# A change to a kernel

A Trainium2 kernel in Tile. Each change is traced through the code before it is run; then its result is given, and at the end why.

## The inputs

From the reference program:

~~~python
D_MODEL = 1024
BATCH = 1
SEQ = 128
DEPTH = 1
DEC_BATCH = 1
DEC_SEQ = 128
PAST_LEN = 128
GRID_W = 64
D_INNER = 2 * D_MODEL
HEAD_DIM = 64
N_HEADS = D_INNER // HEAD_DIM
N_GROUPS = 8
HEADS_PER_GROUP = N_HEADS // N_GROUPS
D_STATE = 128
SSM_CONV = 5
CHUNK = 128
D_XBC = D_INNER + 2 * N_GROUPS * D_STATE
D_CONF = D_MODEL
CONF_KERNEL = 31
N_EXPERTS = 32
TOP_K = 4
D_EXPERT = D_MODEL
SWIGLU_LIMIT = 7.0
SWIGLU_ALPHA = 1.702
D_IN_PROJ = D_INNER + D_XBC + 2 * N_HEADS + 2 * D_CONF + 2 * D_MODEL
EPS = 1e-6
kernel_name = "hybrid_ssd_conformer_moe_diffusion_step"
~~~

The reference program's inputs, by name, type and shape:

~~~text
x_prompt: float32 [1, 128, 1024]
x_sample: float32 [1, 128, 1024]
state_ssm: float32 [1, 1, 2, 32, 64, 128]
c: float32 [1, 1024]
c_ctx: float32 [1024]
w_ada: float32 [1, 1024, 6144]
b_ada: float32 [1, 6144]
norm_mix: float32 [1, 1024]
norm_ffn: float32 [1, 1024]
w_in: float32 [1, 1024, 10304]
ssm_conv_w: float32 [1, 5, 4096]
ssm_conv_b: float32 [1, 4096]
dt_bias: float32 [1, 2, 32]
a_log: float32 [1, 2, 32]
d_skip: float32 [1, 32]
ssm_norm_w: float32 [1, 2048]
w_ssd_out: float32 [1, 2048, 1024]
conf_dw_w: float32 [1, 31, 1024]
conf_dw_b: float32 [1, 1024]
conf_ln_w: float32 [1, 1024]
conf_ln_b: float32 [1, 1024]
w_conf_out: float32 [1, 1024, 1024]
b_conf_out: float32 [1, 1024]
b_gate: float32 [1, 2048]
w_o: float32 [1, 1024, 1024]
w_router: float32 [1, 1024, 32]
b_router: float32 [1, 32]
w_gu: float32 [1, 32, 1024, 2048]
b_gu: float32 [1, 32, 2048]
w_down: float32 [1, 32, 1024, 1024]
b_down: float32 [1, 32, 1024]
norm_final: float32 [1024]
~~~

## The kernel

This version passes the check below. Parts that the changes do not touch are left out, as marked.

~~~python
from contextlib import ExitStack
import numpy as np
import concourse.bass as bass
import concourse.tile as tile
from concourse import mybir
from concourse._compat import with_exitstack
F32 = mybir.dt.float32
F32R = mybir.dt.float32r
BF16 = mybir.dt.bfloat16
I32 = mybir.dt.int32
U32 = mybir.dt.uint32
AF = mybir.ActivationFunctionType
ALU = mybir.AluOpType
PSUM = bass.MemoryType.PSUM
P = 128
D = 1024
KC = D // P
T = 256
NG = 8
NE = 32
TOPK = 4
CAP = 64
OVER = 32
SPLIT_G = 1000
CONV_LAG = 4
EPS = 1e-6
_SEGS = [("conv_w", 160), ("conv_b", 32), ("dw_b", 8), ("ln_w", 8), ("ln_b", 8),
         ("b_conf", 8), ("b_gate", 16), ("ssm_nw", 16), ("norm_mix", 8), ("norm_ffn", 8),
         ("b_ada", 48), ("d_skip", 16), ("norm_final", 8)]
# ... lines 30 to 36 left out
IMW = 314
SEG0, SEG1, SEGSTEP = 15, 158, 79
NOUT = 286
@with_exitstack
def hybrid_step(ctx, tc, A):
    nc = tc.nc
    V, S, G, PE = nc.vector, nc.scalar, nc.gpsimd, nc.tensor
    con = ctx.enter_context(tc.tile_pool(name="con", bufs=1))
    wk = ctx.enter_context(tc.tile_pool(name="wk", bufs=1))
# ... lines 46 to 54 stand in the diff
    def bank(tag, name, bufs):
        return ps.tile([P, 512], F32, name=name, tag=tag, bufs=bufs)
    def piece(tag, name, src, shape, pool=None):
        t = (pool or big).tile(shape, F32, name=name, tag=tag)
        nc.sync.dma_start(t, src)
        return t
    cT = s1.tile([P, KC, 32], F32, name="cT", tag="m40", bufs=2)
    nc.sync.dma_start(cT, A["c_pack"])
    xn = keep.tile([P, KC, T], F32, name="xn", tag="xn", bufs=1)
    S.dma_start(xn, A["x_pack"])
    prm = con.tile([P, NPRM], F32, name="prm")
    S.dma_start(prm, A["prm"])
# ... lines 67 to 69 left out
    w_r = con.tile([P, KC, NE], F32, name="w_r")
    b_r = con.tile([1, NE], F32, name="b_r")
    def col(name, j, n=1):
        return prm[:, COL[name] + j:COL[name] + j + n]
    ada_w = A["w_ada"].rearrange("l (k p) n -> p (l k) n", p=P)
    nring = [0]
    def ring():
        t = f"r{nring[0] % 2}"
# ... lines 78 to 84 stand in the diff
            nc.sync.dma_start(t[:, k], ada_w[:, k, i * 512:(i + 1) * 512])
        return t
    jp = s1.tile([P, P], I32, name="jp", tag="bt", bufs=1)
    G.iota(jp, pattern=[[1, P]], base=0, channel_multiplier=-1)
    ident = con.tile([P, P], F32, name="ident")
    V.tensor_scalar(ident, jp, 0.0, None, op0=ALU.is_equal)
    m_ge = mc.tile([P, P], F32, name="m_ge")
    V.tensor_scalar(m_ge, jp, 0.0, None, op0=ALU.is_ge)
    m_le = mc.tile([P, P], F32, name="m_le")
    V.tensor_scalar(m_le, jp, 0.0, None, op0=ALU.is_le)
    r_gt = mc.tile([P, P], F32R, name="r_gt")
    V.tensor_scalar(r_gt, jp, 0.0, None, op0=ALU.is_gt)
    r_lt = mc.tile([P, P], F32R, name="r_lt")
    V.tensor_scalar(r_lt, jp, 0.0, None, op0=ALU.is_lt)
    iof = con.tile([P, CAP], F32, name="iof")
    G.iota(iof, pattern=[[1, CAP]], base=0, channel_multiplier=0, allow_small_or_imprecise_dtypes=True)
    ones = con.tile([P, P], F32, name="ones")
    V.memset(ones, 1.0)
    b_gt = con.tile([P, P], BF16, name="b_gt")
    V.tensor_scalar(b_gt, jp, 0.0, None, op0=ALU.is_gt)
    b_one = con.tile([P, P], BF16, name="b_one")
    V.memset(b_one, 1.0)
    sel3 = con.tile([96, NE], BF16, name="sel3")
    for i in range(3):
        V.tensor_copy(sel3[32 * i:32 * i + 32, :], ident[32 * i:32 * i + 32, 32 * i:32 * i + 32])
    m_cv = mc.tile([P, NE], F32, name="m_cv")
    for i in range(4):
        V.tensor_scalar(m_cv[32 * i:32 * i + 32, :], ident[32 * i:32 * i + 32, 32 * i:32 * i + 32], 0.5, None, op0=ALU.mult)
    mhalf = con.tile([P, 2], F32, name="mhalf")
    V.memset(mhalf, -0.5)
    selp = mc.tile([P, 2], F32, name="selp")
    V.tensor_add(selp, ident[:, 0:2], ident[:, 32:34])
    V.tensor_add(selp, selp, ident[:, 64:66])
    V.tensor_add(selp, selp, ident[:, 96:98])
    def rstd_of(sums, scale, eps, name, n=2):
        v = wk.tile([P, n], F32, name=name + "v", tag="rv", bufs=2)
        V.tensor_scalar(v, sums, scale, eps, op0=ALU.mult, op1=ALU.add)
        r = wk.tile([P, n], F32, name=name, tag="rr", bufs=2)
        G.tensor_tensor(r, v, mhalf[:, 0:n], ALU.pow)
        return r
    def bcast_rows(out, cols):
        for s in range(2):
            PE.transpose(out[:, s * P:(s + 1) * P], cols[:, s:s + 1].to_broadcast([P, P]), ident)
    def col_sums(out, sq, k, last):
        for s in range(2):
            PE.matmul(out[:, s:s + 1], sq[:, s * P:(s + 1) * P], ones[:, 0:1],
                      start=(k == 0 and s == 0), stop=last, skip_group_check=True)
    th = s1.tile([P, KC, 32], F32, name="th", tag="m41", bufs=2)
    S.activation(th, cT, AF.Tanh, scale=0.5)
    sc_ = mc.tile([P, KC, 32], F32, name="sc_")
    V.scalar_tensor_tensor(sc_, th, 1.0, cT, op0=ALU.add, op1=ALU.mult)
    V.tensor_scalar(sc_, sc_, 0.5, None, op0=ALU.mult)
    mod = con.tile([P, 48, 2], F32, name="mod")
    def do_ada(i, w):
        pm = bank("A", f"pm{i}", 2)
        for r in range(2):
            for j in range(4):
                PE.matmul(pm[32 * j:32 * j + 32, :], sc_[:, 4 * r + j, :], w[:, 4 * r + j, :],
                          start=(r == 0), stop=(r == 1), skip_group_check=True)
        sb = wk.tile([P, 512], F32, name=f"modr{i}", tag="modr", bufs=1)
        S.copy(sb, pm)
        pc = bank("D" if i < 4 else "E", f"pc{i}", 1)
        for b in range(4):
            PE.matmul(pc[:, 2 * b:2 * b + 2], sb[:, b * P:(b + 1) * P], selp, start=True, stop=True)
        V.tensor_tensor(mod[:, 4 * i:4 * i + 4, :], pc[:, 0:8].rearrange("p (b s) -> p b s", s=2),
                        col("b_ada", 4 * i, 4).unsqueeze(2).to_broadcast([P, 4, 2]), ALU.add)
    ada = {i: load_ada(i) for i in range(4)}
    nc.sync.dma_start(w_dt, A["w_dt"])
    nc.sync.dma_start(hcol, A["head_cols"])
    nc.sync.dma_start(w_cd, A["conv_pack"])
# ... lines 155 to 157 left out
    for k in range(KC):
        sq = wk.tile([P, T], F32, name=f"sqx{k}", tag="mj", bufs=2)
        S.activation(sq, xn[:, k, :], AF.Square)
        col_sums(st0, sq, k, k == KC - 1)
    r0 = rstd_of(st0[:, 0:2], 1.0 / D, EPS, "r0")
    rb0 = bank("E", "rb0", 1)
    bcast_rows(rb0, r0)
    for h in range(2):
        V.tensor_tensor(xn[:, 4 * h:4 * h + 4, :], xn[:, 4 * h:4 * h + 4, :],
                        rb0[:, None, 0:T].to_broadcast([P, 4, T]), ALU.mult)
    for i in range(2, 4):
        do_ada(i, ada[i])
    a1 = con.tile([P, KC, 2], F32, name="a1")
# ... lines 171 to 177 stand in the diff
            S.activation(hT[:, 0, k, sl], xn[:, k, sl], AF.Identity, scale=a1[:, k, s:s + 1], bias=mod[:, k, s:s + 1])
            V.tensor_scalar(xn[:, k, sl], xn[:, k, sl], a1[:, k, s:s + 1], mod[:, k, s:s + 1], op0=ALU.mult, op1=ALU.add)
        V.tensor_tensor(hT[:, 1, k, :], xn[:, k, :], hT[:, 0, k, :], ALU.subtract)
    AHEAD, BUFS = 3, 4
    staged = []
    nsplit = [0]
    def ahead(n):
        while len(staged) < n:
            w = next(blocks, None)
            if w is None:
                return
            m = w.shape[2]
            hi = stg.tile([P, KC, P], F32R, name=f"wh{nsplit[0]}", tag="whi", bufs=BUFS)
            lo = stg.tile([P, KC, P], F32R, name=f"wl{nsplit[0]}", tag="wlo", bufs=BUFS)
            S.copy(hi[:, :, 0:m], w)
# ... lines 193 to 195 left out
    def proj(out, hi_m, lo_m, first=True, last=True):
        ahead(1)
        hi, lo, n = staged.pop(0)
        ahead(AHEAD)
        for k in range(KC):
            PE.matmul(out, hi[:, k, 0:n], hi_m[:, k, :], start=first and k == 0, stop=False, skip_group_check=True)
        for k in range(KC):
            PE.matmul(out, hi[:, k, 0:n], lo_m[:, k, :], start=False, stop=False, skip_group_check=True)
        for k in range(KC):
            PE.matmul(out, lo[:, k, 0:n], hi_m[:, k, :], start=False, stop=last and k == KC - 1, skip_group_check=True)
    def proj_h(out):
        proj(out, hT[:, 0], hT[:, 1])
    w_in = A["w_in_pack"]
    w_cf = A["w_conf_out"].rearrange("l (k p) n -> p (l k) n", p=P)
    w_so = A["w_ssd_out"].rearrange("l (k p) n -> p (l k) n", p=P)
    w_o = A["w_o"].rearrange("l (k p) n -> p (l k) n", p=P)
    def weight_blocks():
        def load_in(i):
            return piece(ring(), f"win{i}", w_in[i], [P, KC, 512])
# ... lines 215 to 250 left out
    V.tensor_scalar(cw, col("conv_w", 0, 192), 0.5, None, op0=ALU.mult)
    bg = mc.tile([P, 16], F32, name="bg")
    V.tensor_scalar(bg, col("b_gate", 0, 16), 0.5, None, op0=ALU.mult)
    pdt = bank("A", "pdt", 2)
# ... lines 255 to 264 left out
    V.tensor_scalar(z_, u_, 2.0, None, op0=ALU.add)
# ... lines 266 to 271 left out
    for i in (17, 15, 13, 11, 9, 7, 5, 3):
        V.scalar_tensor_tensor(p_, p_, 1.0 / i, z2, op0=ALU.add, op1=ALU.mult)
    V.scalar_tensor_tensor(p_, p_, 1.0, z_, op0=ALU.add, op1=ALU.mult)
    V.tensor_scalar(x_, x_, 0.0, None, op0=ALU.max)
    dtc = s1.tile([64, 2, T], F32, name="dtc", tag="yo", bufs=1)
    V.scalar_tensor_tensor(dtc[:, 0, :], p_, 2.0, x_, op0=ALU.mult, op1=ALU.add)
# ... lines 278 to 280 left out
    for q in range(2):
        for s in range(2):
            PE.transpose(pv[:, q, s, :], dtc[:, q, s * P:(s + 1) * P], ident[0:64, 0:64])
# ... lines 284 to 286 left out
    S.copy(adt[:, 0], dtT[:, 1])
    V.tensor_tensor(adt[:, 1], dtT[:, 1], adt[:, 0], ALU.subtract)
    pcum = bank("E", "pcum", 1)
    PE.matmul(pcum[:, 0:32], m_ge, dtT[:, 1, 1, 0:32], start=True, stop=True)
    PE.matmul(pcum[:, 32:64], m_le, dtT[:, 1, 1, 32:64], start=True, stop=True)
    dec = mc.tile([P, 2, 32], F32, name="dec")
    S.activation(dec, pcum[:, 0:64].rearrange("p (d h) -> p d h", d=2), AF.Exp)
    cu = keep.tile([P, KC, NOUT], F32, name="cu", tag="cu")
# ... lines 295 to 301 stand in the diff
                S.dma_start(im[32 * h:32 * h + 32, :, b, :], ups[32 * b:32 * b + 32, 2 * c:2 * c + 2, h:h + IMW])
        return im, buf[:, 8 * IMW:]
    def conv_tile31(t, im, wst):
        wst = wst.rearrange("p (b j c) -> p b j c", b=4, j=8)
        V.tensor_tensor(wst.rearrange("p b j c -> p (b j) c"),
                        w_cd[:, 32 * t:32 * t + 32].unsqueeze(2).to_broadcast([P, 32, 32]),
                        m_cv[:, None, :].to_broadcast([P, 32, 32]), ALU.mult)
        yield
        pc = bank("C", f"pcv{t}", 2)
        for j in range(8):
            for b in range(4):
                PE.matmul(pc[32 * b:32 * b + 32, 0:NOUT], wst[:, b, j, :], im[:, t % 2, b, 4 * j:4 * j + NOUT],
                          start=(j == 0), stop=(j == 7), skip_group_check=True)
            if j == 3:
                yield
        S.activation(cu[:, t, :], pc[:, 0:NOUT], AF.Identity, bias=col("dw_b", t))
    def conv():
        for c in range(4):
# ... lines 320 to 323 left out
            im, w1 = loaded[c]
            w0 = s1.tile([P, 1024], F32, name=f"wst{c}", tag="xdt", bufs=1)
            gens = [conv_tile31(2 * c, im, w0), conv_tile31(2 * c + 1, im, w1)]
# ... lines 327 to 332 left out
    def glu(j):
        pg = bank("A", f"pglu{j}", 2)
        proj_h(pg[:, 0:T])
        yield
        proj_h(pg[:, T:2 * T])
        t = wk.tile([P, T], F32, name=f"gt{j}", tag="mj", bufs=2)
        S.activation(t, pg[:, T:2 * T], AF.Tanh, scale=0.5)
        up = ups[:, j, :]
        V.scalar_tensor_tensor(up[:, SEG0:SEG0 + P], t[:, 0:P], 1.0, pg[:, 0:P], op0=ALU.add, op1=ALU.mult)
        V.scalar_tensor_tensor(up[:, SEG1:SEG1 + 2 * SEGSTEP].rearrange("p (r c) -> p r c", r=2)[:, :, 0:64],
                               t[:, P:T].rearrange("p (r c) -> p r c", r=2), 1.0,
                               pg[:, P:T].rearrange("p (r c) -> p r c", r=2), op0=ALU.add, op1=ALU.mult)
        yield
# ... lines 346 to 352 stand in the diff
        pz = bank("A", f"pz{j}", 2)
        proj_h(pz[:, 0:T])
        yield
        proj_h(pz[:, T:2 * T])
        t = s1.tile([P, 512], F32, name=f"zt{j}", tag="ctan", bufs=2)
        S.activation(t, pz, AF.Tanh, scale=0.5)
        z = s1.tile([P, 2, T], F32, name=f"zs{j}", tag="zs", bufs=2)
        V.scalar_tensor_tensor(z.rearrange("p a b -> p (a b)"), t, 1.0, pz, op0=ALU.add, op1=ALU.mult)
        zs[j] = z
        yield
    def conv_tile(acc, i, src, t):
        src = src.rearrange("p (s l) -> p s l", s=2)
        S.activation(acc[:, i], src, AF.Identity, scale=cw[:, 64 + t:65 + t], bias=cw[:, 160 + t:161 + t])
        for k in (0, 1, 3, 4):
            o = k - 2
            a, b = max(0, -o), P - max(0, o)
            V.scalar_tensor_tensor(acc[:, i, :, a:b], src[:, :, a + o:b + o], cw[:, k * 32 + t:k * 32 + t + 1],
                                   acc[:, i, :, a:b], op0=ALU.mult, op1=ALU.add)
    def silu2(acc, name):
        th_ = s1.tile([P, 2, 2, P], F32, name=name + "t", tag="ctan", bufs=2)
        S.activation(th_, acc, AF.Tanh)
        o_ = s1.tile([P, 2, 2, P], F32, name=name, tag=name[:2], bufs=2)
        V.scalar_tensor_tensor(o_, th_, 1.0, acc, op0=ALU.add, op1=ALU.mult)
        return o_
    def xbc(g):
        out = []
        for name, tiles in (("xs", (2 * g, 2 * g + 1)), ("bc", (16 + g, 24 + g))):
            pp = bank("A", f"p{name}{g}", 2)
            acc = s1.tile([P, 2, 2, P], F32, name=f"{name}{g}a", tag="cacc", bufs=2)
            for i, t in enumerate(tiles):
                proj_h(pp[:, i * T:(i + 1) * T])
                conv_tile(acc, i, pp[:, i * T:(i + 1) * T], t)
                if i == 1:
                    out.append(silu2(acc, f"{name}{g}"))
                yield
        ssd_in[g] = out
    def ssd_group(g):
        xs, bc = ssd_in[g]
        h0 = s1.tile([P, 2, 256], F32, name=f"h0_{g}", tag="h0", bufs=2)
        S.dma_start(h0, A["state_pack"][g])
        ptx = bank("C", f"ptx{g}", 2)
        for s in range(2):
            for i in range(2):
                PE.transpose(ptx[:, s * 256 + i * P:s * 256 + (i + 1) * P], xs[:, i, s, :], ident)
# ... lines 397 to 399 left out
        V.tensor_tensor(xdt[:, 0], pxv, dtT[:, 0, :, c0:c0 + 4].unsqueeze(3).to_broadcast([P, 2, 4, 64]), ALU.mult)
# ... lines 401 to 409 left out
        gm = s1.tile([P, 2, 2, P], F32, name=f"gm{g}", tag="gm", bufs=1)
# ... lines 411 to 415 left out
        py = bank("D", f"py{g}", 1)
# ... lines 417 to 449 left out
        yo = s1.tile([P, 2, 4, 64], F32, name=f"yo{g}", tag="yo", bufs=1)
# ... lines 451 to 454 left out
        for t in range(2):
            for d in range(2):
                PE.matmul(pyv[:, t, 1, :], yo[:, d, 2 * t:2 * t + 2, :], ident, start=False, stop=(d == 1),
                          skip_group_check=True)
# ... lines 459 to 485 left out
    def layer_norm():
# ... lines 487 to 505 left out
        for k in range(KC):
            if k % 2 == 0:
                S.activation(xq[:, k:k + 2], xc[:, k:k + 2], AF.Square)
            col_sums(stv, xq[:, k, :], k, k == KC - 1)
        yield
        rl = rstd_of(stv[:, 0:2], 1.0 / D, EPS, "rl")
        rbl = bank("E", "rbl", 1)
        bcast_rows(rbl, rl)
        lnh = con.tile([P, 16], F32, name="lnh")
        V.tensor_scalar(lnh, col("ln_w", 0, 16), 0.5, None, op0=ALU.mult)
        xt2 = keep.tile([P, KC, T], F32, name="xt2", tag="cu")
        for k in range(0, KC, 2):
            two = xc[:, k:k + 2]
            V.tensor_tensor(two, two, rbl[:, None, 0:T].to_broadcast([P, 2, T]), ALU.mult)
# ... lines 520 to 522 left out
            V.scalar_tensor_tensor(two, xt2[:, k:k + 2], 1.0, two, op0=ALU.add, op1=ALU.mult)
            yield
    conv_q, ssd_q, ssd_in, loaded = [conv()], [], {}, {}
    def step(q, n):
        while n and q:
# ... lines 528 to 530 left out
            except StopIteration:
                q.pop(0)
# ... lines 533 to 538 left out
    for j in range(KC):
        for n, _ in enumerate(glu(j)):
# ... lines 541 to 543 left out
    for g in range(NG):
        for n, _ in enumerate(xbc(g)):
# ... lines 546 to 548 left out
                loaded[3] = conv_load(3)
        if g == 0:
            step(conv_q, 1000)
            alloc_late()
        ssd_q.append(ssd_group(g))
        if g % 2 == 0:
# ... lines 555 to 561 stand in the diff
            o = pg[:, i * T:(i + 1) * T]
            proj_h(o)
            S.activation(gt[:, j + i, :], o, AF.Tanh, scale=0.5, bias=bg[:, j + i:j + i + 1])
            yield
    ssd_q.append(layer_norm())
    for j in range(0, 16, 2):
        run(gates(j))
    step(ssd_q, 1000)
    phase.close()
    s2 = phase.enter_context(tc.tile_pool(name="s2", bufs=1))
# ... lines 572 to 574 left out
    for h in range(4):
        sl = slice(4 * h, 4 * h + 4)
        S.copy(yhi[:, sl], yT[:, sl])
        V.tensor_tensor(ylo[:, sl], yT[:, sl], yhi[:, sl], ALU.subtract)
    def split_conf():
        for k in range(0, KC, 2):
            S.copy(chl[:, 0, k:k + 2], xc[:, k:k + 2])
            V.tensor_tensor(chl[:, 1, k:k + 2], xc[:, k:k + 2], chl[:, 0, k:k + 2], ALU.subtract)
            yield
    bp = ctx.enter_context(tc.tile_pool(name="bp", bufs=1, side="right"))
    b3 = bp.tile([96, 2 * D], BF16, name="b3")
    def split_bias():
        for q in range(4):
            sl = slice(q * 512, (q + 1) * 512)
            f = s2.tile([NE, 512], F32, name=f"bf{q}", tag="bf", bufs=1)
            S.dma_start(f, A["b_gu"][0, :, sl])
            t = s2.tile([NE, 512], BF16, name=f"bt{q}", tag="bt", bufs=1)
            S.copy(b3[0:NE, sl], f)
            G.tensor_tensor(f, f, b3[0:NE, sl], ALU.subtract)
            yield
            S.copy(t, f)
            G.tensor_tensor(f, f, t, ALU.subtract)
# ... lines 597 to 603 stand in the diff
            o = po[:, i * T:(i + 1) * T]
            for hf in range(2):
                proj(o, yhi[:, 8 * hf:8 * hf + 8], ylo[:, 8 * hf:8 * hf + 8], first=hf == 0, last=hf == 1)
                if hf == 0:
                    yield
            V.scalar_tensor_tensor(om[:, j + i, :], gt[:, j + i, :], 1.0, o, op0=ALU.add, op1=ALU.mult)
            yield
    for j in range(0, 8, 2):
        run(ssd_out(j))
        if j == 0:
# ... lines 614 to 620 stand in the diff
        o = po[:, (j % 2) * T:(j % 2 + 1) * T]
        proj(o, chl[:, 0], chl[:, 1])
        mj = wk.tile([P, T], F32, name=f"m{j}", tag="mj", bufs=2)
        S.activation(mj, o, AF.Identity, bias=col("b_conf", j))
        V.scalar_tensor_tensor(mj, gt[:, 8 + j, :], 1.0, mj, op0=ALU.add, op1=ALU.mult)
        V.tensor_tensor(mj, mj, om[:, j, :], ALU.add)
        S.copy(mhl[:, 0, j, :], mj)
        V.tensor_tensor(mhl[:, 1, j, :], mj, mhl[:, 0, j, :], ALU.subtract)
    g1h = con.tile([P, KC, 2], F32, name="g1h")
    V.tensor_scalar(g1h, mod[:, 16:24, :], 0.5, None, op0=ALU.mult)
    a2 = con.tile([P, KC, 2], F32, name="a2")
    V.scalar_tensor_tensor(a2, mod[:, 32:40, :], 1.0,
                           col("norm_ffn", 0, 8).unsqueeze(2).to_broadcast([P, 8, 2]),
                           op0=ALU.add, op1=ALU.mult)
    xT = keep.tile([P, KC, T], F32, name="xT", tag="cu")
    S.dma_start(xT, A["x_pack"])
    lgb = con.tile([P, 2, NE], F32, name="lgb")
    plb = bank("E", "plb", 1)
    for s in range(2):
        o = plb[:, s * NE:(s + 1) * NE]
        for k in range(KC):
            PE.matmul(o, mod[:, 24 + k, s:s + 1].to_broadcast([P, P]), w_r[:, k, :], start=(k == 0), stop=False)
# ... lines 643 to 649 stand in the diff
            PE.transpose(pt[:, k * P:(k + 1) * P],
                         mod[:, 24 + 4 * (i % 2) + k, i // 2:i // 2 + 1].to_broadcast([P, P]), ident)
        S.copy(raw[:, 1, i // 2, (i % 2) * 512:(i % 2 + 1) * 512], pt)
    st2 = bank("E", "st2", 1)
    plg = bank("D", "plg", 1)
    for j in range(KC):
        if j % 2 == 0:
            po = bank("A", f"pwo{j}", 2)
        o = po[:, (j % 2) * T:(j % 2 + 1) * T]
        proj(o, mhl[:, 0], mhl[:, 1])
        for s in range(2):
            sl = slice(s * P, (s + 1) * P)
            V.scalar_tensor_tensor(xT[:, j, sl], o[:, sl], g1h[:, j, s:s + 1], xT[:, j, sl], op0=ALU.mult, op1=ALU.add)
            S.activation(h2T[:, j, sl], xT[:, j, sl], AF.Copy, scale=a2[:, j, s:s + 1])
        sq = wk.tile([P, T], F32, name=f"xsq{j}", tag="mj", bufs=2)
        S.activation(sq, xT[:, j, :], AF.Square)
        col_sums(st2, sq, j, j == 7)
        for s in range(2):
            PE.matmul(plg[:, s * NE:(s + 1) * NE], h2T[:, j, s * P:(s + 1) * P], w_r[:, j, :],
                      start=(j == 0 and s == 0), stop=(j == KC - 1), skip_group_check=True)
        if j % 2:
            pt = bank("C", f"pth{j}", 2)
            for s in range(2):
                for i in range(2):
                    PE.transpose(pt[:, (2 * s + i) * P:(2 * s + i + 1) * P], h2T[:, j - 1 + i, s * P:(s + 1) * P], ident)
            S.copy(raw[:, 0, :, (j - 1) * P:(j + 1) * P], pt.rearrange("p (s c) -> p s c", s=2))
    r2 = rstd_of(st2[:, 0:2], 1.0 / D, EPS, "r2")
# ... lines 677 to 707 stand in the diff
    PE.matmul(pp[:, NE:2 * NE], b_gt, sel[:, 1], start=True, stop=False)
# ... lines 709 to 740 stand in the diff
    w_gu, w_dn = A["w_gu"], A["w_down"]
    def load_expert(e):
        out = []
        for c in range(12):
            i = npc[0] % NSLOT
            npc[0] += 1
            if c < 8:
                t = mx[i].tile([P, 1, 2 * D], F32, name=f"gu{e}_{c}", tag="w")
                src = w_gu[0, e, c * P:(c + 1) * P, :].rearrange("(k p) n -> p k n", p=P)
            else:
                t = mx[i].tile([P, 2, D], F32, name=f"dn{e}_{c}", tag="w")
# ... lines 752 to 755 left out
    acc = keep.tile([P, 2, D], F32, name="acc", tag="xn", bufs=1)
    def start_acc():
        pct = bank("E", "pct", 1)
        cbT = sm.tile([NE, 2, P], F32, name="cbT")
        for s in range(2):
            PE.transpose(pct[0:NE, s * P:(s + 1) * P], comb[:, s], ident)
        V.tensor_copy(cbT, pct[0:NE, 0:2 * P].rearrange("e (s t) -> e s t", s=2))
        for s in range(2):
# ... lines 764 to 781 stand in the diff
        banks = [bank("AB"[par], f"{name}pgu{i}", 2) for i in range(2)]
        for k in range(KC):
            for i in range(2):
                for q in range(nq):
                    c0 = i * D + q * wd
                    PE.matmul(banks[i][m * q:m * q + m, 0:wd], xg[:, k, :], w[k][:, 0, c0:c0 + wd],
                              start=(k == 0), stop=False, skip_group_check=True)
        for i in range(2):
            for q in range(nq):
                c0 = i * D + q * wd
                PE.matmul(banks[i][m * q:m * q + m, 0:wd], sel3[:, e:e + 1].to_broadcast([96, m]), b3[:, c0:c0 + wd],
                          start=False, stop=True, skip_group_check=True)
        gm = sm.tile([P, 512], F32, name=name + "gm", tag="gm", bufs=2)[:, 0:wd]
        V.tensor_scalar(gm, banks[0][:, 0:wd], 7.0, None, op0=ALU.min)
        tg = sm.tile([P, 512], F32, name=name + "tg", tag="tg", bufs=1)[:, 0:wd]
        S.activation(tg, gm, AF.Tanh, scale=0.851)
        um = sm.tile([P, 512], F32, name=name + "um", tag="um", bufs=1)[:, 0:wd]
        V.tensor_scalar(um, banks[1][:, 0:wd], 7.0, -7.0, op0=ALU.min, op1=ALU.max)
        V.scalar_tensor_tensor(gm, tg, 1.0, gm, op0=ALU.add, op1=ALU.mult)
        V.scalar_tensor_tensor(gm, um, 1.0, gm, op0=ALU.add, op1=ALU.mult)
        return gm
    def slots_of(out, e, poss):
        for s in range(2):
            n, m = out[s].shape[1:]
            V.tensor_scalar(out[s], iof[:, None, 0:m].to_broadcast([P, n, m]), poss[s], half[:, s, e:e + 1],
                            op0=ALU.is_equal, op1=ALU.mult)
    def scatter_pair(e):
        sg = sm.tile([P, 2, 4, CAP], F32, name=f"sg{e}", tag="sg", bufs=1)
        for i in range(2):
            slots_of([sg[:, s, 1:3] if i else sg[:, s, 0:4:3] for s in range(2)], e + i,
                     [pos[:, s, e + i:e + i + 1] for s in range(2)])
        pst = bank("E", f"pst{e}", 1)
        for s in range(2):
            for q in range(2):
                PE.transpose(pst[:, (2 * s + q) * P:(2 * s + q + 1) * P],
                             sg[:, s, 2 * q:2 * q + 2].rearrange("p a c -> p (a c)"), ident)
        sT = sm.tile([P, 2, 2, P], F32, name=f"sT{e}", tag="sT", bufs=2)
        S.copy(sT, pst.rearrange("p (s q t) -> p s q t", s=2, q=2))
        return sT
    def expert_down(gm, w, name, m, ys, swap):
        nq = P // m
        wd = D // nq
        nb = wd // P
        pat = bank("E", name + "pat", 1)[:, 0:wd]
        for c in range(nb):
            PE.transpose(pat[:, c * P:(c + 1) * P], gm[:, c * P:(c + 1) * P], ident)
        aT = sm.tile([P, 512], F32, name=name + "aT", tag="aT", bufs=1)[:, 0:wd]
        S.copy(aT, pat)
        py = bank("D", name + "py", 1)
        for k in range(KC):
            a0 = (k % nb) * P + (k // nb) * m
            for q in range(nq):
# ... lines 834 to 841 stand in the diff
        sl = slice(q * wd, (q + 1) * wd)
        V.tensor_tensor(acc[:, s, sl], acc[:, s, sl], pc[:, 0:wd], ALU.add)
    def add_pair(sT, ys, name):
# ... lines 845 to 933 stand in the diff
        return np.ascontiguousarray(v.reshape(-1, P).T)
    w_in = a["w_in"][0]
    xo, bo, co, go, ao = 2048, 4096, 5120, 6208, 8256
    order = []
    for c in range(4):
        order += [(go + 256 * c, 256), (go + D + 256 * c, 256)]
    for q in range(4):
        for part in (2 * q, None, 2 * q + 1):
            if part is None:
                order.append((512 * q, 512))
            else:
                order += [(xo + 256 * part, 256), (bo + P * part, P), (co + P * part, P)]
# ... lines 946 to 948 left out
    prm = np.concatenate([
# ... lines 950 to 952 left out
        cols(np.repeat(a["d_skip"].reshape(-1), 64)), cols(a["norm_final"])], axis=1)
# ... lines 954 to 960 left out
    taps = np.zeros((32, D), np.float32)
    taps[:31] = a["conf_dw_w"].reshape(31, D)
    conv_pack = taps.reshape(8, 4, KC, 4, 32).transpose(1, 4, 2, 3, 0).reshape(P, 256)
    ins = {
# ... lines 965 to 970 left out
    for k in ("w_ada", "w_ssd_out", "w_conf_out", "w_o", "w_router", "b_router", "w_gu", "b_gu", "w_down", "b_down"):
        ins[k] = a[k]
    return {k: np.ascontiguousarray(v) for k, v in ins.items()}
_OUTS = {"o_prompt": (P, D), "o_sample": (P, D), "o_state": (NG, P, 512)}
def build(nc, ins):
    A = {k: nc.dram_tensor(f"in_{k}", v.shape, mybir.dt.from_np(v.dtype), kind="ExternalInput").ap()
         for k, v in ins.items()}
    for k, shape in _OUTS.items():
        A[k] = nc.dram_tensor(k, shape, F32, kind="ExternalOutput").ap()
    with tile.TileContext(nc, schedule_with_timeline_sim=True) as tc:
        hybrid_step(tc, A)
def kernel(**inputs):
    import concourse.bacc as _bacc
    from concourse.bass_utils import run_bass_kernel_spmd as _run
    ins = layout(inputs)
# ... lines 986 to 992 left out
~~~

## The check

Each version is built for the chip and then run in the instruction-level simulator with its race detector on. The run must end, and the outputs must be finite and agree with the reference within bounds. A version can fail by a data race, a semaphore race, a deadlock, NaN or inf, wrong values, a read of memory that it has not written, or a refusal by the build. The simulator fills memory that was never written with NaN and refuses most reads of bytes that still belong to an earlier tile. Tile gives a tile its slot at its first write; tiles of one tag take their slots in the order in which the code first writes them, while other ready work may be reordered; a deadlock over slots is found when the kernel is built. The race detector takes semaphore waits and drains, with what follows from them, as order. Queue order serves between TensorE's matmuls and transposes, except in the row-tile case below; on another engine it does not order a compute instruction's write after an earlier compute instruction's read, whatever the distance. It also counts as data races, when nothing orders them, two engines on one PSUM bank and 32-partition quadrant, reads included; two matmuls from different row tiles of one tiling mode into one bank and quadrant; and two Pool instructions in which different Q7 cores both read or both write the same 16 partitions, the cores being counted from each operand's start partition. A wait on an engine's compute instruction covers its earlier compute instructions. Most reads of SBUF or PSUM bytes last written under another tensor's name are refused, padding included.

## Change 1, to the kernel above

~~~diff
--- before.py
+++ after.py
@@ -46,9 +46,11 @@
     keep = ctx.enter_context(tc.tile_pool(name="keep", bufs=1))
     mixer = ctx.enter_context(ExitStack())
     mc = mixer.enter_context(tc.tile_pool(name="mc", bufs=1))
+    hpool = mixer.enter_context(tc.tile_pool(name="hpool", bufs=1))
+    stg = mixer.enter_context(tc.tile_pool(name="stg", bufs=1))
+    gpool = mixer.enter_context(tc.tile_pool(name="gpool", bufs=1))
     big = mixer.enter_context(tc.tile_pool(name="big", bufs=1))
-    stg = mixer.enter_context(tc.tile_pool(name="stg", bufs=1))
-    late_p = mixer.enter_context(tc.tile_pool(name="late", bufs=1))
+    ypool = mixer.enter_context(tc.tile_pool(name="ypool", bufs=1))
     phase = mixer.enter_context(ExitStack())
     s1 = phase.enter_context(tc.tile_pool(name="s1", bufs=1))
     ps = ctx.enter_context(tc.tile_pool(name="ps", bufs=1, space=PSUM))
@@ -78,7 +80,7 @@
         nring[0] += 1
         return t
     def load_ada(i):
-        pool, tag = (late_p, "gs" if i == 2 else "y") if i in (2, 3) else (big, ring())
+        pool, tag = {2: (gpool, "gs"), 3: (ypool, "y")}.get(i) or (big, ring())
         t = pool.tile([P, KC, 512], F32, name=f"ada{i}", tag=tag)
         for h in range(2 if i < 4 else 1):
             k = slice(4 * h, 4 * h + 4) if i < 4 else slice(0, KC)
@@ -171,7 +173,7 @@
     V.scalar_tensor_tensor(a1, mod[:, 8:16, :], 1.0,
                            col("norm_mix", 0, 8).unsqueeze(2).to_broadcast([P, 8, 2]),
                            op0=ALU.add, op1=ALU.mult)
-    hT = big.tile([P, 2, KC, T], F32R, name="hT", tag="hT")
+    hT = hpool.tile([P, 2, KC, T], F32R, name="hT", tag="hT")
     for k in range(KC):
         for s in range(2):
             sl = slice(s * P, (s + 1) * P)
@@ -295,7 +297,7 @@
     ups = keep.tile([P, KC, PADW], F32, name="ups", tag="xn", bufs=1)
     G.memset(ups, 0.0)
     def conv_load(c):
-        buf = late_p.tile([P, 2 * 4 * IMW + 1024], F32, name=f"im{c}", tag=("gs", "y")[c % 2])
+        buf = (gpool, ypool)[c % 2].tile([P, 2 * 4 * IMW + 1024], F32, name=f"im{c}", tag=("gs", "y")[c % 2])
         im = buf[:, 0:8 * IMW].rearrange("p (i b w) -> p i b w", i=2, b=4)
         for b in range(4):
             for h in range(4):
@@ -346,7 +348,7 @@
     yT = xc = None
     def alloc_late():
         nonlocal yT, xc
-        yT = late_p.tile([P, 16, T], F32, name="yT", tag="y")
+        yT = ypool.tile([P, 16, T], F32, name="yT", tag="y")
         xc = keep.tile([P, KC, T], F32, name="xc", tag="xn", bufs=1)
     zs = {}
     def zgate(j):
@@ -555,7 +557,7 @@
             run(zgate(2 * g))
             run(zgate(2 * g + 2))
         run(ada_unit(4 + g))
-    gt = late_p.tile([P, 16, T], F32, name="gates", tag="gs")
+    gt = gpool.tile([P, 16, T], F32, name="gates", tag="gs")
     def gates(j):
         pg = bank("A", f"pgt{j}", 2)
         for i in range(2):
@@ -597,7 +599,7 @@
             S.copy(b3[NE:2 * NE, sl], t)
             S.copy(b3[2 * NE:3 * NE, sl], f)
             yield
-    om = late_p.tile([P, KC, T], F32, name="om", tag="y")
+    om = ypool.tile([P, KC, T], F32, name="om", tag="y")
     def ssd_out(j):
         po = bank("A", f"pso{j}", 2)
         for i in range(2):
@@ -614,7 +616,7 @@
             ssd_q.append(split_conf())
             ssd_q.append(split_bias())
     step(ssd_q, 1000)
-    mhl = big.tile([P, 2, KC, T], F32R, name="mhl", tag="hT")
+    mhl = hpool.tile([P, 2, KC, T], F32R, name="mhl", tag="hT")
     for j in range(KC):
         if j % 2 == 0:
             po = bank("A", f"pcf{j}", 2)
@@ -643,7 +645,7 @@
         PE.matmul(o, ones[0:1, :], b_r, start=False, stop=True)
     V.tensor_copy(lgb, plb[:, 0:2 * NE].rearrange("p (s e) -> p s e", s=2))
     h2T = keep.tile([P, KC, T], F32, name="h2T", tag="xn", bufs=1)
-    raw = late_p.tile([P, 2, 2, D], F32, name="raw", tag="gs")
+    raw = gpool.tile([P, 2, 2, D], F32, name="raw", tag="gs")
     for i in range(4):
         pt = bank("C", f"psh{i}", 2)
         for k in range(4):
@@ -677,31 +679,21 @@
     lg = con.tile([P, 2, NE], F32, name="lg")
     for s in range(2):
         V.scalar_tensor_tensor(lg[:, s], plg[:, s * NE:(s + 1) * NE], r2[:, s:s + 1], lgb[:, s], op0=ALU.mult, op1=ALU.add)
-    phase.close()
-    hp = ctx.enter_context(tc.tile_pool(name="hp", bufs=1, side="right"))
-    h2 = hp.tile([P, 2, D], F32, name="h2")
-    for s in range(2):
-        for q in range(2):
-            sl = slice(q * 512, (q + 1) * 512)
-            V.scalar_tensor_tensor(h2[:, s, sl], raw[:, 0, s, sl], r2[:, s:s + 1], raw[:, 1, s, sl], op0=ALU.mult, op1=ALU.add)
-    mixer.close()
-    sm = ctx.enter_context(tc.tile_pool(name="sm", bufs=1))
-    b_dn = sm.tile([NE, D], F32, name="b_dn", tag="xg", bufs=2)
-    S.dma_start(b_dn, A["b_down"][0])
-    comb = sm.tile([P, 2, NE], F32, name="comb")
-    sel = sm.tile([P, 2, NE], BF16, name="sel")
+    half = con.tile([P, 2, NE], F32, name="half")
+    comb = con.tile([P, 2, NE], F32, name="comb")
+    sel = con.tile([P, 2, NE], BF16, name="sel")
     i32 = iof[:, 0:NE]
     top = []
     for s in range(2):
-        m8 = sm.tile([P, 8], F32, name=f"m8{s}")
+        m8 = con.tile([P, 8], F32, name=f"m8{s}")
         V.max(m8, lg[:, s])
-        ix = sm.tile([P, 8], U32, name=f"ix{s}")
+        ix = con.tile([P, 8], U32, name=f"ix{s}")
         V.max_index(ix, m8, lg[:, s])
-        ixf = sm.tile([P, 8], F32, name=f"ixf{s}")
+        ixf = con.tile([P, 8], F32, name=f"ixf{s}")
         V.tensor_copy(ixf, ix)
         V.tensor_scalar(sel[:, s], i32, ixf[:, 0:1], None, op0=ALU.is_equal)
         for j in range(1, TOPK):
-            V.scalar_tensor_tensor(sel[:, s], i32, ixf[:, j:j + 1], sel[:, s], op0=ALU.is_equal, op1=ALU.add)
+            last_sel = V.scalar_tensor_tensor(sel[:, s], i32, ixf[:, j:j + 1], sel[:, s], op0=ALU.is_equal, op1=ALU.add)
         top.append((m8, ixf))
     pp = bank("E", "pp", 1)
     PE.matmul(pp[:, 0:NE], b_gt, sel[:, 0], start=True, stop=True)
@@ -709,32 +701,46 @@
     PE.matmul(pp[:, NE:2 * NE], b_one, sel[:, 0], start=False, stop=True)
     PE.matmul(pp[:, 2 * NE:3 * NE], b_one, sel[:, 0], start=True, stop=False)
     PE.matmul(pp[:, 2 * NE:3 * NE], b_one, sel[:, 1], start=False, stop=True)
-    pos = sm.tile([P, 2, NE], F32, name="pos")
+    pos = con.tile([P, 2, NE], F32, name="pos")
     V.scalar_tensor_tensor(pos, pp[:, 0:2 * NE].rearrange("p (s e) -> p s e", s=2), 1.0, sel, op0=ALU.add, op1=ALU.mult)
     V.tensor_scalar(pos, pos, -1.0, None, op0=ALU.add)
     def combine():
         for s in range(2):
             m8, ixf = top[s]
-            ngm = sm.tile([P, 1], F32, name=f"ngm{s}")
+            ngm = con.tile([P, 1], F32, name=f"ngm{s}")
             V.tensor_scalar(ngm, m8[:, 0:1], -1.0, None, op0=ALU.mult)
-            pr = sm.tile([P, TOPK], F32, name=f"pr{s}")
-            tot = sm.tile([P, 1], F32, name=f"tot{s}")
+            pr = con.tile([P, TOPK], F32, name=f"pr{s}")
+            tot = con.tile([P, 1], F32, name=f"tot{s}")
             S.activation(pr, m8[:, 0:TOPK], AF.Exp, bias=ngm, accum_out=tot)
             V.reciprocal(tot, tot)
             V.tensor_scalar(pr, pr, tot, None, op0=ALU.mult)
-            tmp = sm.tile([P, NE], F32, name=f"tmp{s}")
+            tmp = con.tile([P, NE], F32, name=f"tmp{s}")
             V.tensor_scalar(comb[:, s], i32, ixf[:, 0:1], pr[:, 0:1], op0=ALU.is_equal, op1=ALU.mult)
             for j in range(1, TOPK):
                 V.tensor_scalar(tmp, i32, ixf[:, j:j + 1], pr[:, j:j + 1], op0=ALU.is_equal, op1=ALU.mult)
                 V.tensor_tensor(comb[:, s], comb[:, s], tmp, ALU.add)
         V.tensor_scalar(half, comb, 0.5, None, op0=ALU.mult)
-    cnt = sm.tile([1, NE], F32, name="cnt")
+    cnt = con.tile([1, NE], F32, name="cnt")
     V.tensor_scalar(cnt, pp[0:1, 2 * NE:3 * NE], float(CAP), None, op0=ALU.is_gt)
+    g1_0 = con.tile([P, 2, 2, CAP], F32, name="g1_0")
+    g1_ins = V.tensor_tensor(g1_0, iof[:, None, None, :].to_broadcast([P, 2, 2, CAP]),
+                             pos[:, :, 0:2].unsqueeze(3).to_broadcast([P, 2, 2, CAP]), ALU.is_equal)
     for i in range(CAP + OVER, T, OVER):
         V.scalar_tensor_tensor(cnt, pp[0:1, 2 * NE:3 * NE], float(i), cnt, op0=ALU.is_gt, op1=ALU.add)
-    nmore = sm.tile([1, NE], I32, name="nmore")
+    nmore = con.tile([1, NE], I32, name="nmore")
     V.tensor_copy(nmore, cnt)
-    half = sm.tile([P, 2, NE], F32, name="half")
+    phase.close()
+    hp = ctx.enter_context(tc.tile_pool(name="hp", bufs=1, side="right"))
+    h2 = hp.tile([P, 2, D], F32, name="h2")
+    for q, first in enumerate((last_sel, g1_ins)):
+        with tc.issue_after(first.ins):
+            for s in range(2):
+                sl = slice(q * 512, (q + 1) * 512)
+                V.scalar_tensor_tensor(h2[:, s, sl], raw[:, 0, s, sl], r2[:, s:s + 1], raw[:, 1, s, sl], op0=ALU.mult, op1=ALU.add)
+    mixer.close()
+    sm = ctx.enter_context(tc.tile_pool(name="sm", bufs=1))
+    b_dn = sm.tile([NE, D], F32, name="b_dn", tag="bdn", bufs=1)
+    S.dma_start(b_dn, A["b_down"][0])
     NSLOT = 16
     mx = [ctx.enter_context(tc.tile_pool(name=f"mx{i}", bufs=1, side="right")) for i in range(NSLOT)]
     npc = [0]
@@ -764,18 +770,21 @@
             for q in range(2):
                 pa = bank("C", f"pa{s}{q}", 2)
                 PE.matmul(pa, cbT[:, s, :], b_dn[:, q * 512:(q + 1) * 512], start=True, stop=True)
-                V.tensor_copy(acc[:, s, q * 512:(q + 1) * 512], pa)
+                sl = slice(q * 512, (q + 1) * 512)
+                V.tensor_tensor(acc[:, s, sl], acc[:, s, sl], pa, ALU.add)
     def gather(g1, n, name):
         xg = sm.tile([P, KC, 128], F32, name=name, tag="xg", bufs=2)
+        first = None
         for q in range(2):
             pgx = bank("C", f"{name}p{q}", 2)
             for k in range(4):
                 for s in range(2):
                     PE.matmul(pgx[:, k * n:(k + 1) * n], h2[:, s, (4 * q + k) * P:(4 * q + k + 1) * P], g1[:, s],
                               start=(s == 0), stop=(s == 1))
-            (S.copy if q else V.tensor_copy)(xg[:, 4 * q:4 * q + 4, 0:n],
-                                             pgx[:, 0:4 * n].rearrange("p (k c) -> p k c", k=4))
-        return xg
+            ins = (S.copy if q else V.tensor_copy)(xg[:, 4 * q:4 * q + 4, 0:n],
+                                                   pgx[:, 0:4 * n].rearrange("p (k c) -> p k c", k=4))
+            first = first or ins
+        return xg, first
     def expert_up(e, xg, w, par, name, m):
         nq = P // m
         wd = D // nq
@@ -834,8 +843,11 @@
                 c0 = (q ^ swap) * wd
                 PE.matmul(py[m * q:m * q + m, 0:wd], aT[:, a0:a0 + m], w[8 + k // 2][:, k % 2, c0:c0 + wd],
                           start=(k == 0), stop=(k == KC - 1), skip_group_check=True)
-        for q in range(nq):
-            S.copy(ys[q ^ swap][m * q:m * q + m, 0:wd], py[m * q:m * q + m, 0:wd])
+        if nq > 2:
+            S.copy(ys, py[:, 0:wd])
+        else:
+            for q in range(nq):
+                (V.tensor_copy if q % 2 else S.copy)(ys[q ^ swap][m * q:m * q + m, 0:wd], py[m * q:m * q + m, 0:wd])
     def add_out(sT, y, s, q, wd, name):
         pc = bank("C", f"{name}pc{s}{q}", 2)
         PE.matmul(pc[:, 0:wd], sT, y, start=True, stop=True)
@@ -845,89 +857,119 @@
         for s in range(2):
             for q in range(2):
                 add_out(sT[:, s, q, :], ys[q], s, q, 512, name)
-    def gather_pair(e):
-        g1 = sm.tile([P, 2, 2, CAP], F32, name=f"g1_{e}", tag="g1", bufs=1)
-        V.tensor_tensor(g1, iof[:, None, None, :].to_broadcast([P, 2, 2, CAP]),
-                        pos[:, :, e:e + 2].unsqueeze(3).to_broadcast([P, 2, 2, CAP]), ALU.is_equal)
-        return gather(g1.rearrange("p s e c -> p s (e c)"), 2 * CAP, f"xg{e}")
+    def gather_slots(e):
+        g1 = g1_0
+        if e:
+            g1 = sm.tile([P, 2, 2, CAP], F32, name=f"g1_{e}", tag="g1", bufs=1)
+            V.tensor_tensor(g1, iof[:, None, None, :].to_broadcast([P, 2, 2, CAP]),
+                            pos[:, :, e:e + 2].unsqueeze(3).to_broadcast([P, 2, 2, CAP]), ALU.is_equal)
+        xg, ins = gather(g1.rearrange("p s e c -> p s (e c)"), 2 * CAP, f"xg{e}")
+        return {e + i: xg[:, :, i * CAP:(i + 1) * CAP] for i in range(2)}, ins
     def overflow(e, w):
+        m, nq, wd = OVER, P // OVER, D * OVER // P
         over = sm.tile([P, 2], F32, name=f"over{e}", tag="over", bufs=1)
         V.tensor_scalar(over, pos[:, :, e], float(OVER - CAP), None, op0=ALU.add)
-        nq = P // OVER
-        wd = D // nq
         with tc.For_i(0, more, 1):
             V.tensor_scalar(over, over, -float(OVER), None, op0=ALU.add)
-            gx = sm.tile([P, 2, OVER], F32, name=f"gx{e}", tag="g1", bufs=1)
+            gx = sm.tile([P, 2, m], F32, name=f"gx{e}", tag="g1", bufs=1)
             for s in range(2):
-                V.tensor_scalar(gx[:, s], iof[:, 0:OVER], over[:, s:s + 1], None, op0=ALU.is_equal)
-            xo = gather(gx, OVER, f"xo{e}")
-            go = expert_up(e, xo[:, :, 0:OVER], w, 1 - e % 2, f"o{e}", OVER)
-            sg = sm.tile([P, 2, nq, OVER], F32, name=f"so{e}", tag="sg", bufs=1)
+                V.tensor_scalar(gx[:, s], iof[:, 0:m], over[:, s:s + 1], None, op0=ALU.is_equal)
+            px = bank("C", f"px{e}", 2)
+            for s in range(2):
+                for q in range(nq):
+                    PE.matmul(px[m * q:m * q + m, 0:wd], gx[:, s], h2[:, s, q * wd:(q + 1) * wd],
+                              start=(s == 0), stop=(s == 1), skip_group_check=True)
+            xs = sm.tile([P, wd], F32, name=f"xs{e}", tag="um", bufs=1)
+            V.tensor_copy(xs, px[:, 0:wd])
+            pxt = bank("C", f"pxt{e}", 2)
+            for c in range(wd // P):
+                PE.transpose(pxt[:, c * P:(c + 1) * P], xs[:, c * P:(c + 1) * P], ident)
+            xo = sm.tile([P, nq, wd // P, m], F32, name=f"xo{e}", tag="xg", bufs=2)
+            S.copy(xo, pxt[:, 0:wd].rearrange("p (c q s) -> p q c s", q=nq, s=m))
+            sg = sm.tile([P, 2, nq, m], F32, name=f"so{e}", tag="sg", bufs=1)
             slots_of([sg[:, s] for s in range(2)], e, [over[:, s:s + 1] for s in range(2)])
+            go = expert_up(e, xo.rearrange("p q c s -> p (q c) s"), w, 1 - e % 2, f"o{e}", m)
             pst = bank("E", f"pso{e}", 1)
             for s in range(2):
                 PE.transpose(pst[:, s * P:(s + 1) * P], sg[:, s].rearrange("p a c -> p (a c)"), ident)
             sT = sm.tile([P, 2, P], F32, name=f"sTo{e}", tag="sT", bufs=2)
             S.copy(sT, pst[:, 0:2 * P].rearrange("p (s t) -> p s t", s=2))
             yo = sm.tile([P, wd], F32, name=f"yo{e}", tag="tg", bufs=1)
-            expert_down(go, w, f"o{e}", OVER, [yo] * nq, 0)
+            expert_down(go, w, f"o{e}", m, yo, 0)
+            pcs = [bank("C" if q < 2 else "BA"[e % 2], f"o{e}pc{q}", 2) for q in range(nq)]
             for s in range(2):
-                for q in range(nq):
-                    r = slice(OVER * q, OVER * (q + 1))
-                    add_out(sT[r, s, :], yo[r], s, q, wd, f"o{e}")
-    xgs = {0: gather_pair(0)}
-    ups_, ys, sT, done = {}, {}, {}, None
+                for c in (0, 64):
+                    for q in range(nq):
+                        r = slice(m * q, m * q + m)
+                        PE.matmul(pcs[q][c:c + 64, s * wd:(s + 1) * wd], sT[r, s, c:c + 64], yo[r],
+                                  start=(s == 0), stop=(s == 1), skip_group_check=True)
+            for q in range(nq):
+                sl = slice(q * wd, (q + 1) * wd)
+                V.tensor_tensor(acc[:, :, sl], acc[:, :, sl], pcs[q].rearrange("p (s c) -> p s c", s=2), ALU.add)
+    xgs, xg_ins = gather_slots(0)
+    acts, ys, sT = {}, {}, {}
     def down(e):
         if e % 2 == 0:
             ys[e] = [sm.tile([P, 512], F32, name=f"y{e}{q}", tag=f"y{q}", bufs=1) for q in range(2)]
-        expert_down(*ups_.pop(e), f"e{e}", CAP, ys[e - e % 2], e % 2)
+        expert_down(*acts.pop(e), f"e{e}", CAP, ys[e - e % 2], e % 2)
     for e in range(NE):
         w = load_expert(e)
-        o = (e % 2) * CAP
         more = nc.values_load(nmore[0:1, e:e + 1], min_val=0, max_val=(T - CAP) // OVER)
-        if done is not None:
-            add_pair(sT.pop(done), ys.pop(done), f"e{done}")
-            done = None
-        gm = expert_up(e, xgs[e - e % 2][:, :, o:o + CAP], w, e % 2, f"e{e}", CAP)
-        ups_[e] = (gm, w)
-        if e == 0:
-            combine()
-            start_acc()
         if e > 0:
             down(e - 1)
+        if e == 1:
+            start_acc()
+        if e == NE - 1:
+            x1, g2, nf = (mx[i].tile([P, 2, D], F32, name=n, tag="w") for i, n in enumerate(("x1", "g2", "nf")))
+            for i in range(2):
+                sl = slice(i * 512, (i + 1) * 512)
+                for s in range(2):
+                    px = bank("C", f"px1_{s}{i}", 2)
+                    for k in range(4):
+                        PE.transpose(px[:, k * P:(k + 1) * P], xT[:, 4 * i + k, s * P:(s + 1) * P], ident)
+                    V.tensor_copy(x1[:, s, sl], px)
+                    pg = bank("C", f"pg2_{s}{i}", 2)
+                    for k in range(4):
+                        PE.transpose(pg[:, k * P:(k + 1) * P], mod[:, 40 + 4 * i + k, s:s + 1].to_broadcast([P, P]), ident)
+                    S.copy(g2[:, s, sl], pg)
+                pn = bank("C", f"pnf{i}", 2)
+                for k in range(4):
+                    PE.transpose(pn[:, k * P:(k + 1) * P], col("norm_final", 4 * i + k).to_broadcast([P, P]), ident)
+                S.copy(nf[:, 0, sl], pn)
+        acts[e] = (expert_up(e, xgs.pop(e), w, e % 2, f"e{e}", CAP), w)
+        if e == 0:
+            with tc.issue_after(xg_ins.ins):
+                combine()
+                V.memset(acc, 0.0)
         if e % 2:
             sT[e - 1] = scatter_pair(e - 1)
             if e + 1 < NE:
-                xgs[e + 1] = gather_pair(e + 1)
+                xgs.update(gather_slots(e + 1)[0])
         elif e:
-            done = e - 2
+            add_pair(sT.pop(e - 2), ys.pop(e - 2), f"e{e - 2}")
         with tc.If(more > 0):
             overflow(e, w)
-    down(NE - 1)
-    add_pair(sT[NE - 2], ys[NE - 2], f"e{NE - 2}")
-    ss = sm.tile([P, 2], F32, name="fss")
-    nf = sm.tile([P, D], F32, name="nf", tag="xg", bufs=2)
-    for i in range(2):
-        pt = bank("C", f"pnf{i}", 2)
-        for k in range(4):
-            PE.transpose(pt[:, k * P:(k + 1) * P], col("norm_final", 4 * i + k).to_broadcast([P, P]), ident)
-        S.copy(nf[:, i * 512:(i + 1) * 512], pt)
     for s in range(2):
         for q in range(2):
             sl = slice(q * 512, (q + 1) * 512)
-            pg2 = bank("A", f"pg2_{s}{q}", 2)
-            px1 = bank("B", f"px1_{s}{q}", 2)
-            for k in range(4):
-                b = 4 * q + k
-                PE.transpose(pg2[:, k * P:(k + 1) * P], mod[:, 40 + b, s:s + 1].to_broadcast([P, P]), ident)
-                PE.transpose(px1[:, k * P:(k + 1) * P], xT[:, b, s * P:(s + 1) * P], ident)
-            V.tensor_tensor(acc[:, s, sl], acc[:, s, sl], pg2, ALU.mult)
-            V.tensor_tensor(acc[:, s, sl], acc[:, s, sl], px1, ALU.add)
-        x2 = sm.tile([P, D], F32, name=f"x2_{s}", tag="xg", bufs=2)
-        S.activation(x2, acc[:, s], AF.Square, accum_out=ss[:, s:s + 1])
-        rf = rstd_of(ss[:, s:s + 1], 1.0 / D, EPS, f"rf{s}", 1)
-        V.scalar_tensor_tensor(acc[:, s], acc[:, s], rf, nf, op0=ALU.mult, op1=ALU.mult)
-        nc.sync.dma_start(A["o_prompt" if s == 0 else "o_sample"], acc[:, s])
+            V.tensor_tensor(acc[:, s, sl], acc[:, s, sl], g2[:, s, sl], ALU.mult)
+            V.tensor_tensor(acc[:, s, sl], acc[:, s, sl], x1[:, s, sl], ALU.add)
+    down(NE - 1)
+    ss = sm.tile([P, 2, 2], F32, name="fss")
+    for s in range(2):
+        for q in range(2):
+            sl = slice(q * 512, (q + 1) * 512)
+            pc = bank("C", f"pcl{s}{q}", 2)
+            PE.matmul(pc, sT[NE - 2][:, s, q, :], ys[NE - 2][q], start=True, stop=True)
+            V.tensor_tensor(g2[:, s, sl], pc, g2[:, s, sl], ALU.mult)
+            V.tensor_tensor(acc[:, s, sl], acc[:, s, sl], g2[:, s, sl], ALU.add)
+            S.activation(x1[:, s, sl], acc[:, s, sl], AF.Square, accum_out=ss[:, s, q:q + 1])
+        V.tensor_tensor(ss[:, s, 0:1], ss[:, s, 0:1], ss[:, s, 1:2], ALU.add)
+        rf = rstd_of(ss[:, s, 0:1], 1.0 / D, EPS, f"rf{s}", 1)
+        for q in range(2):
+            sl = slice(q * 512, (q + 1) * 512)
+            V.scalar_tensor_tensor(acc[:, s, sl], acc[:, s, sl], rf, nf[:, 0, sl], op0=ALU.mult, op1=ALU.mult)
+            nc.sync.dma_start(A["o_prompt" if s == 0 else "o_sample"][:, sl], acc[:, s, sl])
 def layout(inputs):
     a = {k: np.asarray(v) for k, v in inputs.items()}
     def cols(v):
~~~

### Trace

**Step 1. Hunks in order.**
- Pools: `late_p` splits into `gpool` (tag gs) and `ypool` (tag y). `hT`/`mhl` move to `hpool`, and `stg` opens earlier.
- `load_ada`, `conv_load`, `yT`, `gt`, `om`, `raw`: same tags, new pools.
- Routing: `half`, `comb`, `sel`, `m8`, `ix`, `pos`, `cnt`, `nmore` and others move from `sm` to `con`. `g1_0` is new, and `phase.close()` comes later.
- `h2` is written under `tc.issue_after`. `b_dn` gets tag "bdn".
- `start_acc` adds instead of copying. `gather` also returns an instruction.
- `expert_down`: one copy for nq > 2, otherwise ScalarE and VectorE share the copies.
- `overflow`: new gather through `px`, `xs`, `pxt`, `xo`, and new output banks `pcs`.
- Main loop: `down(e-1)` before `expert_up(e)`, `add_pair` at even e, `x1`/`g2`/`nf` in `mx[0..2]`, new tail.

**Step 2. Pools.** Does `.get(i) or (big, ring())` alter the ring count? The tuple for i = 2, 3 is truthy, so `ring()` runs only for other i, as in the old conditional. `raw` in `gpool` is read by `h2` before `mixer.close()`. The later pools on the left open after that close. No printed use of `late_p` remains; omitted lines cannot be read.

**Step 3. Space at the end.**
- Right side: b3 4096 + h2 8192 + 16 × 8192 = 143360.
- `sm`: xg 8192, bdn 4096, cbT 1024, gm 4096, tg 2048, um 2048, sg 2048, sT 4096, aT 2048, g1 1024, y0 and y1 4096, small tiles 64; 34880.
- `keep`: cu 9152, xn about 10200 (PADW is unseen).
- `wk` about 4224.
- `con` about 5570 + 2620 = 8190.

The sum is about 210000, against about 208 KiB. It fits, provided `w_dt`, `hcol` and `w_cd` (omitted lines) are not in `con`. The mixer's peak also grows by the 2.6 KB of `con`. Its total cannot be formed, because `s2` and `mc` tiles are left out. This remains a risk.

**Step 4. `issue_after`.** `last_sel` ends as the s = 1, j = 3 instruction. The q = 0 halves of `h2` follow it and the q = 1 halves follow `g1_ins`. Can that form a cycle? `last_sel` needs `lg`; `g1_ins` needs `pos`, and `pos` needs `pp` and `sel`. None needs `h2`. `xg_ins` is VectorE's copy of `pgx` q = 0 and needs `h2` and `g1_0`; `combine()` and the memset come after it and feed neither. There is no cycle. The edges are added and Tile's own dependencies stay.

**Step 5. First reads.** `half` and `comb` are written by `combine()` at e = 0. Their readers are `slots_of` in `overflow(0)`, traced later, and `start_acc` at e = 1. `acc` gets `V.memset(acc, 0.0)` at e = 0 before `overflow(0)` adds to it. `start_acc` then adds the bias, so an overflow sum from e = 0 survives. `b_dn` has its own slot until e = 1.

**Step 6. `overflow` numbers.** m = 32, nq = 4, wd = 256.
- `px[32q:32q+32, 0:256]` takes K = 128 matmuls in four column tiles, each with its own quadrant. The s = 0 start clears that quadrant alone.
- `xs` fills all 128 partitions. `pxt` column c·128 + 32q + slot, row p, holds feature 256q + 128c + p.
- `xo` is ordered (q c), so k = 2q + c matches feature block k.
- `S.copy(xo, ...)` has three free dimensions.

The layout is right.

**Step 7. `pcs`.** Do different row tiles meet in one bank? The matmul takes `sT[r, s, c:c + 64]` with rows 32q into `pcs[q]`, so each row tile has its own bank: two of C and two of "BA"[e % 2]. For e = 0 that is B, and `expert_up` in overflow used "AB"[1] = B, released after its `gm`/`um` reads; for e = 1 both are A. For s = 0 start clears quadrants 0-1 at c = 0 and 2-3 at c = 64. For s = 1, columns 256-511 have clear bits, so it overwrites, as the Trainium skill's PSUM page says. All 128 rows × 512 columns are written before `V.tensor_tensor(acc[:, :, sl], ...)`, which has one PSUM input.

**Step 8. `expert_down`.** For nq = 4, py has four quadrants written, so `S.copy(ys, py[:, 0:wd])` reads only written data. For nq = 2, ScalarE reads partitions 0-63 and VectorE 64-127: different quadrants, which that page allows. With swap = 1, odd q = 1 puts columns 0-511 in `ys[0][64:128]`, matching the (0,1) pair of `sg`; `ys[1]` matches (2,3).

**Step 9. Slots by hand.**
- xg (2): xg0, xo0, xg2, xo1. xg2 takes xo0's slot; xo1 takes xg0's, whose last reader `expert_up(1)` is already traced.
- sT (2): sTo0, sT0, sTo1; at e = 2 `add_pair(0)` releases sT0, then sTo2.
- gm (2): gm_e and go; `down(e)` comes before gm_{e+1}.
- y0, y1 (1): y2 is written at e = 3, `add_pair(0)` read at e = 2; `down(1)` ran at the start of e = 2.
- um: `xs` is read by the transposes before `expert_up` writes um.
- tg: `yo` follows go's tg.

No first write waits on something traced after it.

**Step 10. `mx` at e = 31.** Expert 30 starts at piece 360, slot 8: its gu pieces take 8-15 and its dn pieces 0-3. Expert 31 starts at 372, slots 4-15. `x1`, `g2`, `nf` take slots 0-2, whose readers are `overflow(30)` and `down(30)`, the latter traced just before this block. No clash with expert 31. `nf` is written and read only in `nf[:, 0]`; `x1` and `g2` get all four blocks.

**Step 11. Tail.** `acc` holds pairs 0-28, the bias and all overflows, since `overflow(31)` precedes the tail. It becomes acc·g2 + x1. `down(31)` completes `ys[30]`; then pc·g2 is added for the last pair. This is the old sum distributed. `add_pair(28)` ran at e = 30, so each pair is counted once. The two accumulators in `ss` are added before `rstd_of`. `x1` is overwritten only after its use. The output DMA covers half rows disjoint from VectorE's next write.

**Step 12. Weighing.** The riskiest new access is `pcs`, four row tiles over four banks; `PE.matmul(pcs[q][c:c + 64, ...` closes it with one row tile per bank. What is left open is space in the mixer phase, where printed lines show no excess. The forecast is a pass.

Verdict before the run: it passes the check (chance of passing: 73 in 100).

### Result

The version passed the check.

## Why change 1 passed

A near version failed with a data race:

~~~text
PsumBankConflict: PSUM bank conflict (core 0): PE WRITE(o11pc00_9851) and the earlier PE WRITE(o11pc00_9851) both use PSUM bank 4, partitions 0-31, and nothing orders them: the earlier instruction is PE instruction #4629 and engine PE is only synchronized with PE instructions through #4628. PSUM collision: two Tensor Engine matmuls from different row tiles (stationary operands at SBUF partitions 0 and 32, tiling mode 32x64) write the same PSUM bank quadrant (partitions 0-63 and 0-63) without ordering. The PE array runs different row tiles of one tiling mode concurrently; on trn2 this is NRT error 1004 (PSUM_COLLISION) at 4 or more fp32 columns per matmul and silently wrong sums at 1-2 column [cut]
~~~

From that version to this one:

~~~diff
--- before.py
+++ after.py
@@ -897,14 +897,14 @@
             yo = sm.tile([P, wd], F32, name=f"yo{e}", tag="tg", bufs=1)
             expert_down(go, w, f"o{e}", m, yo, 0)
+            pcs = [bank("C" if q < 2 else "BA"[e % 2], f"o{e}pc{q}", 2) for q in range(nq)]
             for s in range(2):
-                for h in range(2):
-                    pc = bank("C", f"o{e}pc{s}{h}", 2)
-                    for q in (2 * h, 2 * h + 1):
+                for c in (0, 64):
+                    for q in range(nq):
                         r = slice(m * q, m * q + m)
-                        for c in (0, 64):
-                            PE.matmul(pc[c:c + 64, (q % 2) * wd:(q % 2 + 1) * wd], sT[r, s, c:c + 64], yo[r],
-                                      start=(q % 2 == 0), stop=(q % 2 == 1), skip_group_check=True)
-                    sl = slice(h * 512, (h + 1) * 512)
-                    V.tensor_tensor(acc[:, s, sl], acc[:, s, sl], pc, ALU.add)
+                        PE.matmul(pcs[q][c:c + 64, s * wd:(s + 1) * wd], sT[r, s, c:c + 64], yo[r],
+                                  start=(s == 0), stop=(s == 1), skip_group_check=True)
+            for q in range(nq):
+                sl = slice(q * wd, (q + 1) * wd)
+                V.tensor_tensor(acc[:, :, sl], acc[:, :, sl], pcs[q].rearrange("p (s c) -> p s c", s=2), ALU.add)
     xgs, xg_ins = gather_slots(0)
     acts, ys, sT = {}, {}, {}
~~~

The deciding rule: matmuls from different row tiles of one tiling mode must not write one PSUM bank and quadrant unordered. Both the message and the Trainium skill's PSUM page state it.

The place is the scatter in `overflow`. With m = 32, `sT[r, s, c:c + 64]` and `yo[r]` start at partitions 0, 32, 64 and 96, so the four q are four row tiles.

The near version put q = 0 and q = 1 (and likewise 2 and 3) into one `pc`, at different columns. The message shows this for `o11pc00`: stationary operands at partitions 0 and 32, both on bank 4, partitions 0-63, PE ordered only through #4628. Disjoint columns are no defence, because the rule counts bank and quadrant.

This version writes `pcs = [bank("C" if q < 2 else "BA"[e % 2], ...) for q in range(nq)]`, so each bank receives one row tile only, and `s * wd` selects its column half. The s = 0 pass with `start` clears the bits, and the s = 1 pass overwrites columns 256-511.

The starting kernel was protected by `add_out`, which took its own `bank("C", f"{name}pc{s}{q}", 2)` for every q.

On a chip. No chip run of this version is shown, and a pass in the simulator leaves that open.

The trace in hindsight. Step 7 decided it, with one bank per row tile and a correct account of which halves are cleared and overwritten.

One false count, in step 3: "5570 + 2620". The tiles that change 1 puts in `con` add 2672 bytes before padding (`g1_0` 1024, `half`, `comb`, `pos` 256 each, `tmp` 256 in all, `cnt` and `nmore` 128 each, `sel` 128, the rest 240); the room left stays near 3 KB.

Steps 2 and 3 rested partly on left-out lines. The result settles the doubt over mixer space and over `w_dt`, `hcol` and `w_cd`: the build found room.

To carry over. When a change packs small-K matmuls whose operands start at different 32-partition offsets, list the PSUM bank and quadrant of each and check that no two row tiles of one tiling mode share one unordered, even at disjoint columns.
